# A change to a kernel

A Trainium2 kernel in raw Bass. Each change is traced through the code before it is run; then its result is given, and at the end why.

## The inputs

From the reference program:

~~~python
D_MODEL = 1024
BATCH = 1
SEQ = 256
DEPTH = 2
DEC_BATCH = 8
DEC_SEQ = 1
PAST_LEN = 2048
PAGE_SIZE = 128
N_EVEN = (DEPTH + 1) // 2
N_ODD = DEPTH // 2
MIX_WIDTH = D_MODEL
HG_HEADS = 4
HG_DK = 128
HG_DV = MIX_WIDTH // 2 // HG_HEADS
GLA_HEADS = 4
GLA_DV = MIX_WIDTH // 2 // GLA_HEADS
GLA_DK = GLA_DV // 2
GLA_RANK = 16
GLA_GATE_NORM = 16.0
ML_HEADS = 4
ML_DV = MIX_WIDTH // ML_HEADS
ML_DK = ML_DV // 2
CONV_W = 4
ML_QK = 2 * ML_HEADS * ML_DK
D_FF_DENSE = 2816
D_FF_EXPERT = 3584
N_EXPERTS = 8
TOP_K = 2
CHUNK = 64
EPS = 1e-5
ALPHA = (2.0 * DEPTH) ** 0.25
BETA = (8.0 * DEPTH) ** -0.25
EVEN_WIDTHS = (HG_HEADS * HG_DK, HG_HEADS * HG_DK, HG_HEADS * HG_DV, HG_HEADS * HG_DV,
               GLA_HEADS * GLA_DK, GLA_HEADS * GLA_DK, GLA_HEADS * GLA_DV, GLA_HEADS * GLA_DV,
               GLA_RANK)
EVEN_IN = (2 * HG_HEADS * HG_DK + 2 * HG_HEADS * HG_DV + 2 * GLA_HEADS * GLA_DK
           + 2 * GLA_HEADS * GLA_DV + GLA_RANK)
F32 = jnp.float32
~~~

The reference program's inputs, by name, type and shape:

~~~text
x_prompt: float32 [1, 256, 1024]
x_sample: float32 [8, 1, 1024]
state_hgrn: float32 [1, 8, 4, 128, 128]
state_gla: float32 [1, 8, 4, 64, 128]
state_mlstm_C: float32 [1, 8, 4, 128, 256]
state_mlstm_n: float32 [1, 8, 4, 128]
state_mlstm_m: float32 [1, 8, 4]
state_mlstm_conv: float32 [1, 8, 3, 1024]
w_in_even: float32 [1, 1024, 3600]
hg_lower_bounds: float32 [2, 512]
w_gk: float32 [1, 16, 256]
b_gk: float32 [1, 256]
gn_hg: float32 [1, 128]
gn_gla: float32 [1, 128]
w_out_even: float32 [1, 1024, 1024]
w1_dense: float32 [1, 1024, 2816]
w3_dense: float32 [1, 1024, 2816]
w2_dense: float32 [1, 2816, 1024]
w_in_odd: float32 [1, 1024, 3080]
b_gate_odd: float32 [1, 8]
conv_w: float32 [1, 4, 1024]
conv_b: float32 [1, 1024]
hn_w: float32 [1, 1024]
w_out_odd: float32 [1, 1024, 1024]
w_router: float32 [1, 1024, 8]
w1_moe: float32 [1, 8, 1024, 3584]
w3_moe: float32 [1, 8, 1024, 3584]
w2_moe: float32 [1, 8, 3584, 1024]
ln1_g: float32 [2, 1024]
ln1_b: float32 [2, 1024]
ln2_g: float32 [2, 1024]
ln2_b: float32 [2, 1024]
~~~

## The kernel

This version passes the check below. Parts that the changes do not touch are left out, as marked.

~~~python
import concourse.bass as bass
from concourse import mybir
from contextlib import ExitStack
import numpy as np
F32 = mybir.dt.float32
F32R = mybir.dt.float32r
I32 = mybir.dt.int32
U32 = mybir.dt.uint32
ALU = mybir.AluOpType
ACT = mybir.ActivationFunctionType
AX = mybir.AxisListType
P = 128
D = 1024
KD = D // P
NP_ = 256
NS = 8
N = NP_ + NS
# ... lines 18 to 30 left out
MH = 4
MDV = 256
ML_SCALE = 128 ** -0.5
# ... lines 34 to 59 left out
SAMPLES_BEHIND = [[], [0, 1], [2, 3], [4, 5], [6, 7]]
PAIRS = len(SAMPLES_BEHIND) - 1
# ... lines 62 to 75 left out
def bc(ap, shape):
    return ap.to_broadcast(list(shape))
def decoder_step(nc, A):
    ctx = ExitStack()
    with ctx:
        def sb(name, shape, dt=F32):
            return ctx.enter_context(nc.sbuf_tensor(name, shape, dt))
        def sem(name):
            return ctx.enter_context(nc.semaphore(name))
# ... lines 85 to 101 left out
        SQ = sb("SQ", [P, KD, N])
# ... lines 103 to 112 left out
        def vec_(n, i=0, w=1):
            a = VEC[n][0] + i
            return vec[:, a:a + w]
        ident, ones = con_("ident"), con_("ones")
        eps, one = con_("eps"), con_("one")
        cur = [0]
        def region(cols, rows=P):
            a = cur[0]
            cur[0] += cols
            assert cur[0] <= ARENA, cur[0]
            return arena[0:rows, a:a + cols]
# ... lines 124 to 134 left out
        S = region(KT * P).rearrange("p (j n) -> p j n", j=KT)
# ... lines 136 to 154 left out
        qk = region(KD * N).rearrange("p (j n) -> p j n", j=KD)
# ... lines 156 to 163 left out
        Cout = region(MH * 257).rearrange("p (h n) -> p h n", h=MH)
        acol = region(2 * MH).rearrange("p (s h) -> p s h", s=2)
# ... lines 166 to 172 stand in the diff
        bcrow = region(NP_ + 3 * NS, MH)
# ... lines 174 to 180 stand in the diff
        xtok = region(3 * D).rearrange("p (t n) -> p t n", t=3)
        sE = region(BLK)
# ... lines 183 to 207 left out
        state0_loaded, state1_loaded, conv_loaded = sem("state0_loaded"), sem("state1_loaded"), sem("conv_loaded")
        psum_ready = sem("psum_ready")
        bank_free = [sem(f"bank_free{b}") for b in range(8)]
        act_own, dve_own, pool_own = sem("act_own"), sem("dve_own"), sem("pool_own")
# ... lines 212 to 225 left out
        u_ready, conv_done, qk_ready, v1_ready, og_ready = (sem("u_ready"), sem("conv_done"), sem("qk_ready"),
                                                            sem("v1_ready"), sem("og_ready"))
        lgi_ready, lga_ready, lgl_ready, rows_ready, exprow_ready = (sem("lgi_ready"), sem("lga_ready"), sem("lgl_ready"),
                                                                     sem("rows_ready"), sem("exprow_ready"))
# ... lines 230 to 236 stand in the diff
                                                                         sem("sel_ready"), sem("jobs_ready"), sem("more_ready"))
        racc_ready = sem("racc_ready")
# ... lines 239 to 261 left out
        jobs = ["gr"] + [("z", i) for i in range(4)] + [("glag", 0), ("glag", 1)] + [("z", i) for i in range(4, 28)]
        jobs += [("kt", m) for m in range(KT // 2)] + [("vt", m) for m in range(HV // 2)] + [("vst", 0), ("vst", 1)]
        jobs += [("sc", 0), ("sc", 1), ("u0", 0), ("u1", 0), ("sc", 2), ("sc", 3), ("o", 0),
                 ("u0", 1), ("u1", 1)]
        for c in range(1, NC + 1):
            if c < NC - 1:
                jobs += [("u0", c + 1), ("u1", c + 1)]
            if c < NC:
                jobs += [("o", c)]
            for b in SAMPLES_BEHIND[c]:
                jobs += [("vb0", b), ("vb1", b)]
            if c >= 2:
                jobs += [("os", c - 2)]
        jobs += [("os", NC - 1)] + [("ss", h) for h in range(HV)] + [("mix", 0, j) for j in range(KD)] + [("mean", 0), ("var", 0)]
# ... lines 276 to 282 stand in the diff
            if h < MH:
                jobs += [("kt1", h), ("sc1", h), ("en", h)]
            for b in SAMPLES_BEHIND[h]:
                jobs += [("wb", b, 0), ("wb", b, 1)]
            if h == 0:
# ... lines 288 to 300 stand in the diff
        J = {n: i for i, n in enumerate(jobs)}
        NJOB = len(jobs)
        assert len(J) == NJOB
# ... lines 304 to 307 left out
        tiles += [(LS[("w13", f)], i, (n, f)) for f in range(FD) for i, n in enumerate(("h1", "h3"))]
        TIN1 = len(tiles)
        tiles += [(LS[("w_in1", i - i % 3)], i % 3, ("y", i)) for i in range(24)]
        TOUT1 = len(tiles)
# ... lines 312 to 315 left out
        def wait_slot_used(eng, load):
            if load in last_tile:
                eng.wait_ge(low_ready, last_tile[load] + 1)
            else:
                eng.wait_ge(psum_ready, J[("mix", 1, load - LS[("w2", 0)])] + 1)
        def see(eng, name):
            eng.wait_ge(psum_ready, J[name] + 1)
            return bank[J[name] % 8]
        def freed(name):
            return bank_free[J[name] % 8]
        class Own:
            def __init__(self, eng, s):
                self.eng, self.s, self.n = eng, s, 0
            def settle(self, ins):
                ins.then_inc(self.s, 1)
                self.n += 1
                self.eng.wait_ge(self.s, self.n)
            def start(self, ins):
                ins.then_inc(self.s, 1)
                self.n += 1
            def wait(self):
                self.eng.wait_ge(self.s, self.n)
# ... lines 338 to 370 left out
        def _(pe):
            at = [0]
            def job(name):
                assert jobs[at[0]] == name, (jobs[at[0]], name)
                n = at[0]
                at[0] += 1
                if n >= 8:
                    pe.wait_ge(bank_free[n % 8], n // 8)
                return bank[n % 8]
            def done(ins):
                ins.then_inc(psum_ready, 1)
# ... lines 382 to 385 left out
            def product(out, lhs, rhs, k):
                for c in range(k):
                    mm = pe.matmul(out, lhs(c), rhs(c), start=(c == 0), stop=(c == k - 1))
                return mm
# ... lines 390 to 393 left out
            def projection(first, last, stage):
                for g in range(first, last):
                    out = job(tiles[g][2])[:, 0:N]
                    pe.wait_ge(low_ready, g + 1)
                    for c in range(KD):
                        if g == first:
                            pe.wait_ge(xl_ready, KD * stage + c + 1)
                        w = slice(c * P, (c + 1) * P)
                        mm = split_product(out, whi[:, g % NSPLIT, w], wlo[:, g % NSPLIT, w], Xh[:, c, :], Xl[:, c, :],
                                           c == 0, c == KD - 1)
                    done(mm)
# ... lines 405 to 511 left out
            def layernorm(n, squares=True):
# ... lines 513 to 516 left out
                for k in range(KD):
                    pe.wait_ge(r_ready, KD * n + k + 1)
                    mm = pe.matmul(out[:, 0:N], ones, R[:, k, :], start=(k == 0), stop=(k == KD - 1))
                mm.then_inc(psum_ready, 1)
                out = job(("var", n)) if n < 3 else bank[1]
                for k in range(KD):
                    pe.wait_ge(sq_ready, KD * n + k + 1)
                    mm = pe.matmul(out[:, 0:N], ones, SQ[:, k, :], start=(k == 0), stop=(k == KD - 1))
                mm.then_inc(psum_ready, 1)
            pe.wait_ge(y_ready, HV)
            projection(TOUT0, T13, 1)
            layernorm(0)
            pe.wait_ge(x_ready, KD)
            projection(T13, TIN1, 2)
            for j in range(KD):
# ... lines 532 to 536 left out
                    mm = pe.matmul(out[:, 0:N], w[:, f * P:(f + 1) * P], hT[:, f, :], start=(f == 0), stop=(f == FD - 1))
                done(mm)
            layernorm(1)
# ... lines 540 to 546 stand in the diff
                for i in range(4):
                    mm = pe.transpose(out[:, i * P:(i + 1) * P], v1[:, 2 * m + i // 2, (i % 2) * P:(i % 2 + 1) * P], ident)
                done(mm)
            for m in range(2):
                out = job(("vs1", m))
                for i in range(4):
                    mm = pe.transpose(out[0:NS, i * P:(i + 1) * P], v1[:, 4 * m + i, NP_:N], ident)
                done(mm)
            def spread_two(h):
                for b in SAMPLES_BEHIND[h]:
# ... lines 557 to 570 stand in the diff
                mm = pe.transpose(out[:, s * MH:(s + 1) * MH], rows[:, 0, s * P:(s + 1) * P], ident[0:MH, 0:MH])
            done(mm)
            pe.wait_ge(exprow_ready, 1)
            pe.wait_ge(qk_ready, KD)
            picks = [bc(ident[0:MH, h:h + 1], [MH, P]) for h in range(MH)]
# ... lines 576 to 578 left out
            done(mm)
            for h in range(2):
                done(pe.matmul(job(("bc", h))[:, 0:NP_], picks[h], bcrow[:, 0:NP_], start=True, stop=True))
            for h in range(MH):
                q, k = qk[:, h, :], qk[:, MH + h, :]
# ... lines 584 to 586 left out
                done(mm)
                out = job(("sc1", h))
                pe.matmul(out[:, 0:NP_], k[:, 0:P], q[:, 0:NP_], start=True, stop=True)
                done(pe.matmul(out[:, NP_:NP_ + P], k[:, P:NP_], q[:, P:NP_], start=True, stop=True))
                done(pe.matmul(job(("en", h))[:, 0:NP_], picks[h], enrow, start=True, stop=True))
# ... lines 592 to 598 stand in the diff
                pr = Pr[:, h % 2, :]
                out = job(("num", h))
                for v in range(2):
                    c0 = h * MDV + v * P
                    pe.matmul(out[:, v * NP_:(v + 1) * NP_], vtok[:, 0, c0:c0 + P], pr[:, 0:NP_], start=True, stop=False)
                    mm = pe.matmul(out[:, v * NP_ + P:(v + 1) * NP_], vtok[:, 1, c0:c0 + P], pr[:, NP_:NP_ + P],
                                   start=False, stop=True)
                done(mm)
# ... lines 607 to 614 stand in the diff
                    pe.matmul(out[:, 0:MDV], kw[:, h % 2, s, :], vtok[:, s, h * MDV:(h + 1) * MDV],
                              start=(s == 0), stop=(s == 1))
                for s in range(2):
                    mm = pe.matmul(out[:, MDV:MDV + 1], kw[:, h % 2, s, :], one, start=(s == 0), stop=(s == 1))
                done(mm)
# ... lines 620 to 634 stand in the diff
            pe.wait_ge(x_ready, 3 * KD)
            for t, (t0, n) in enumerate(TT):
                done(product(job(("lg", t))[0:n, 0:NE], lambda c: X[:, c, t0:t0 + n], lambda c: wrout[:, c, :], KD))
            for t, (t0, n) in enumerate(TT):
                for a in range(2):
# ... lines 640 to 642 left out
                    done(mm)
            pe.wait_ge(sel_ready, 1)
            out = job("rank")
            for t in range(3):
                for s in range(t + 1):
                    mm = pe.matmul(out[:, t * NE:(t + 1) * NE], con_("before") if s == t else ones, sel[:, s, :],
                                   start=(s == 0), stop=(s == t))
            done(mm)
            done(product(job("count")[:, 0:NE], lambda c: ones, lambda c: sel[:, c, :], 3))
# ... lines 652 to 736 left out
        def _(act):
# ... lines 738 to 748 left out
            def round_input(src, k):
                A_(Xh[:, k, :], src[:, k, :], ACT.Copy).then_inc(xh_ready, 1)
            def round_tile(g):
                load, part, _ = tiles[g]
                act.wait_ge(slot_loaded[load % RING], 16 * (load // RING + 1))
                if g >= NSPLIT:
                    act.wait_ge(psum_ready, J[tiles[g - NSPLIT][2]] + 1)
                A_(whi[:, g % NSPLIT, :], ring[:, load % RING, part * D:(part + 1) * D], ACT.Copy).then_inc(high_ready, 1)
# ... lines 757 to 764 left out
            def take(name, out, func, n=N, rows=P, **kw):
                return A_(out, see(act, name)[0:rows, 0:n], func, **kw)
            take("gr", gr_sb, ACT.Copy, rows=RANK).then_inc(freed("gr"), 1)
            act.wait_ge(freed("gr"), 1)
            act.nop().then_inc(gr_ready, 1)
            for h in range(HG):
                round_tile(h + NSPLIT)
                take(("z", h), g0[:, h, :], ACT.Sigmoid).then_inc(sig_ready, 1)
                take(("z", h), k0[:, h, :], ACT.Sigmoid, scale=-1.0).then_inc(freed(("z", h)), 1)
            for h in range(HG):
                round_tile(4 + h + NSPLIT)
                take(("z", 4 + h), q0[:, h, :], ACT.Silu).then_inc(freed(("z", 4 + h)), 1)
            for h in range(HV):
                round_tile(8 + h + NSPLIT)
                take(("z", 8 + h), gate0[:, h, :], ACT.Silu).then_inc(freed(("z", 8 + h)), 1)
# ... lines 780 to 784 left out
            A_(glt[:, 1], glt[:, 1], ACT.Ln, bias=one).then_inc(gla_l_ready, 1)
            for j in range(GPAIR):
                round_tile(16 + j + NSPLIT)
                take(("z", 16 + j), k0[:, HG + j, :], ACT.Copy).then_inc(freed(("z", 16 + j)), 1)
            for j in range(GPAIR):
# ... lines 790 to 794 left out
                own.wait()
                act.nop().then_inc(freed(("z", 18 + j)), 1)
            for h in range(HG):
                round_tile(20 + h + NSPLIT)
                take(("z", 20 + h), v0[:, h, :], ACT.Copy).then_inc(freed(("z", 20 + h)), 1)
# ... lines 800 to 805 left out
            own.wait()
# ... lines 807 to 809 left out
            for h in range(HG, HV):
                round_tile(20 + h + NSPLIT)
                take(("z", 20 + h), v0[:, h, :], ACT.Copy).then_inc(freed(("z", 20 + h)), 1)
            for h in range(HV):
                act.wait_ge(freed(("z", 20 + h)), J[("z", 20 + h)] // 8 + 1)
# ... lines 815 to 820 left out
            for m in range(HV // 2):
                act.wait_ge(freed(("vt", m)), J[("vt", m)] // 8 + 1)
                act.nop().then_inc(vtok_ready, 1)
            for m in range(2):
                take(("vst", m), vsh[:, m * 512:(m + 1) * 512], ACT.Copy, n=512, rows=NS).then_inc(vsh_ready, 1)
            for c in range(NC):
                own.start(A_(o0[:, :, c * CH:(c + 1) * CH], see(act, ("o", c))[:, :].rearrange("p (h t) -> p h t", h=HV),
                             ACT.Copy))
                own.wait()
                act.nop().then_inc(freed(("o", c)), 1)
            for g in range(PAIRS):
                own.start(A_(o0[:, :, NP_ + 2 * g:NP_ + 2 * g + 2],
                             see(act, ("os", g))[:, 0:HV * 2].rearrange("p (h t) -> p h t", h=HV), ACT.Copy))
                own.wait()
                act.nop().then_inc(freed(("os", g)), 1)
            act.nop().then_inc(o_ready, 1)
            for h in range(HV):
                A_(SQ[:, h, :], o0[:, h, :], ACT.Square).then_inc(osq_ready, 1)
            for h in range(HV):
                take(("ss", h), SQ[:, h, :], ACT.Ln, scale=1.0 / P, bias=eps).then_inc(freed(("ss", h)), 1)
            for h in range(HV):
                act.wait_ge(freed(("ss", h)), J[("ss", h)] // 8 + 1)
                A_(SQ[:, h, :], SQ[:, h, :], ACT.Exp, scale=-0.5).then_inc(rms_ready, 1)
# ... lines 844 to 848 left out
            def layernorm(n):
                for k in range(KD):
                    if k % 2 == 0:
                        act.wait_ge(centred, KD // 2 * n + k // 2 + 1)
                    A_(SQ[:, k, :], R[:, k, :], ACT.Square).then_inc(sq_ready, 1)
# ... lines 854 to 856 left out
                else:
                    act.wait_ge(psum_ready, NJOB + 2)
# ... lines 859 to 862 left out
                A_(nm[:], nm[:], ACT.Exp, scale=-0.5).then_inc(rstd_ready, 1)
                for k in range(KD):
                    act.wait_ge(scaled, KD * n + k + 1)
                    A_(X[:, k, :], R[:, k, :], ACT.Identity, bias=vec_(LN_OF[n][1], k)).then_inc(x_ready, 1)
                    if n < 2:
                        A_(Xh[:, k, :], R[:, k, :], ACT.Identity, bias=vec_(LN_OF[n][1], k)).then_inc(xh_ready, 1)
            layernorm(0)
            for f in range(FD):
# ... lines 871 to 873 left out
                act.nop().then_inc(freed(("h1", f)), 1)
# ... lines 875 to 883 left out
            act.dma_start(n0, A["n0"]).then_inc(conv_loaded, 16)
            act.wait_ge(vtok_ready, HV // 2)
            act.dma_start(state[:, 0:8192], A["state1"]).then_inc(state1_loaded, 16)
# ... lines 887 to 889 left out
            A_(rows[:, 2, :], rows[:, 2, :], ACT.Ln, bias=one[0:MH]).then_inc(lga_ready, 1)
            def silu_qk(i):
                act.wait_ge(conv_done, i + 1)
                A_(qk[:, i, :], uc[:, i % 2, :], ACT.Silu).then_inc(qk_ready, 1)
            for i in range(KD):
# ... lines 895 to 897 left out
                take(("y", i), up[:, i, 3:3 + NP_], ACT.Copy, n=NP_).then_inc(u_ready, 1)
                own.start(A_(us[:, i, 3, :], see(act, ("y", i))[:, NP_:N], ACT.Copy))
                act.wait_ge(u_ready, i + 1)
                own.wait()
                act.nop().then_inc(freed(("y", i)), 1)
            for i in range(KD):
# ... lines 904 to 907 left out
                own.wait()
# ... lines 909 to 920 left out
            own.start(A_(bcrow[:, NP_ + 2 * NS:NP_ + 3 * NS], rows[:, 4, NP_:N], ACT.Exp, scale=-1.0))
            own.wait()
            act.nop().then_inc(exprow_ready, 1)
            act.wait_ge(qk_ready, KD)
            for m in range(4):
                for s in range(2):
                    own.start(A_(vtok[:, s, 2 * m * P:(2 * m + 2) * P].rearrange("p (j n) -> p j n", j=2),
                                 see(act, ("vt1", m))[:, :].rearrange("p (j s n) -> p j s n", j=2, s=2)[:, :, s, :],
                                 ACT.Copy))
                own.wait()
                act.nop().then_inc(freed(("vt1", m)), 1)
                act.nop().then_inc(vtok1_ready, 1)
            for m in range(2):
                take(("vs1", m), vsh[:, m * 512:(m + 1) * 512], ACT.Copy, n=512, rows=NS).then_inc(vsh1_ready, 1)
            own.settle(take("acol", acol.rearrange("p s h -> p (s h)"), ACT.Copy, n=2 * MH))
            act.nop().then_inc(freed("acol"), 1)
            def decays(h):
                act.wait_ge(arg_ready, h + 1)
                if h >= 2:
                    act.wait_ge(kw_ready, h - 1)
                own.start(A_(Dk[:, h % 2, 0:NP_], arg[:, h % 2, 0:NP_], ACT.Exp, bias=acol[:, 0, h:h + 1]))
# ... lines 942 to 970 stand in the diff
            A_(w12[:, 0, :], w12[:, 0, :], ACT.Exp).then_inc(route2, 1)
            for t, (t0, n) in enumerate(TT):
                for a in range(2):
                    own.settle(take(("xt", t, a), xtok[0:n, t, a * 512:(a + 1) * 512], ACT.Copy, n=512, rows=n))
# ... lines 975 to 978 left out
            def take_gathered(j):
                for a in range(2):
                    act.wait_ge(xg_psum, j * 2 + (a + 1))
                    A_(xgh[:, 4 * a:4 * a + 4, :].rearrange("p k n -> p (k n)"), bank[6 + a], ACT.Copy)\
                        .then_inc(xgh_ready, 1)
            def round_granule(j, g):
# ... lines 985 to 988 left out
                A_(whi[:, g % NSPLIT, :], ring[:, s % RING, (g % 3) * D:(g % 3 + 1) * D], ACT.Copy).then_inc(whi_ready, 1)
            def expert(j, last=False):
                for g in range(NSPLIT, GPJ):
# ... lines 992 to 996 left out
                    if g in TURNED_AT:
                        b = TURNED_AT[g]
                        act.wait_ge(t_psum, j * NBLK + (b + 1))
                        A_(hTh[:, b % 2].rearrange("p f n -> p (f n)"), bank[TURN_BANK[b]], ACT.Copy).then_inc(hTh_ready, 1)
                act.wait_ge(gt_psum, j + 1)
                A_(GT, bank[3][:, 0:N], ACT.Copy).then_inc(gt_ready, 1)
# ... lines 1003 to 1005 left out
                A_(yE[:, 0:BLK], bank[4], ACT.Copy).then_inc(yE_ready, 1)
# ... lines 1007 to 1010 left out
                A_(yE[:, BLK:D], bank[5], ACT.Copy).then_inc(yE_ready, 1)
# ... lines 1012 to 1022 left out
        def _(dve):
# ... lines 1024 to 1038 left out
            V.tensor_tensor(lbt[:, 0, :], vec_("lb0", 0, HG), vec_("lb1", 0, HG), ALU.subtract).then_inc(lb_diff_ready, 1)
# ... lines 1040 to 1042 left out
            for h in range(HG):
                dve.wait_ge(sig_ready, h + 1)
                own.start(V.tensor_scalar(g0[:, h, :], g0[:, h, :], lbt[:, 2, h:h + 1], lbt[:, 1, h:h + 1], ALU.mult, ALU.add))
                dve.wait_ge(freed(("z", h)), J[("z", h)] // 8 + 1)
                own.start(V.tensor_scalar(k0[:, h, :], k0[:, h, :], lbt[:, 2, h:h + 1], None, ALU.mult))
                own.wait()
# ... lines 1049 to 1069 left out
            dve.wait_ge(freed(("z", 19)), J[("z", 19)] // 8 + 1)
# ... lines 1071 to 1077 left out
            own.wait()
# ... lines 1079 to 1081 left out
            for m in range(KT // 2):
                own.settle(V.tensor_copy(ktok0[:, 2 * m:2 * m + 2].rearrange("p j a n -> p (j a n)"), see(dve, ("kt", m))[:, :]))
                dve.nop().then_inc(freed(("kt", m)), 1)
                dve.wait_ge(freed(("kt", m)), J[("kt", m)] // 8 + 1)
# ... lines 1086 to 1096 left out
            def probabilities(c):
# ... lines 1098 to 1102 left out
                dve.wait_ge(freed(("sc", c)), J[("sc", c)] // 8 + 1)
# ... lines 1104 to 1106 left out
            def advance(c):
# ... lines 1108 to 1116 left out
                if c < NC - 1:
                    if c:
                        dve.wait_ge(psum_ready, J[("o", c)] + 1)
# ... lines 1120 to 1127 left out
            for c in range(1, NC + 1):
# ... lines 1129 to 1132 left out
                for b in SAMPLES_BEHIND[c]:
# ... lines 1134 to 1140 left out
                    own.wait()
                    for nme in ("vb0", "vb1"):
                        dve.nop().then_inc(freed((nme, b)), 1)
                    V.tensor_tensor(S0[:, :, b, :], S0[:, :, b, :], Tmp, ALU.add).then_inc(snew_ready, 1)
                    dve.wait_ge(snew_ready, b + 1)
            dve.wait_ge(o_ready, 1)
            dve.wait_ge(freed(("z", 15)), J[("z", 15)] // 8 + 1)
# ... lines 1148 to 1160 left out
            def residual(n):
                for k in range(KD):
                    for g in SPLIT_IN[n][k]:
                        rest_of_tiles(g, g + 1)
                    V.scalar_tensor_tensor(out=R[:, k, :], in0=X[:, k, :], scalar=ALPHA, in1=see(dve, ("mix", n, k))[:, 0:N],
                                           op0=ALU.mult, op1=ALU.add).then_inc(r_ready, 1)
                    dve.wait_ge(r_ready, KD * n + k + 1)
                    dve.nop().then_inc(freed(("mix", n, k)), 1)
            def layernorm(n):
                if n < 3:
                    out = see(dve, ("mean", n))
                else:
                    dve.wait_ge(psum_ready, NJOB + 1)
# ... lines 1174 to 1177 left out
                for i in range(KD // 2):
                    r = R[:, 2 * i:2 * i + 2, :]
                    V.tensor_tensor(r, r, bc(nm[:].unsqueeze(1), [P, 2, N]), ALU.add).then_inc(centred, 1)
# ... lines 1181 to 1193 left out
            for f in range(FD):
                dve.wait_ge(silu_ready, f + 1)
                V.tensor_tensor(hT[:, f, :], sil[:, f % 2, :], see(dve, ("h3", f))[:, 0:N], ALU.mult).then_inc(h_ready, 1)
# ... lines 1197 to 1202 left out
            own.start(V.tensor_scalar(rows[:, 0, :], see(dve, "gi")[0:MH, 0:N], bgate[:, 0:1], None, ALU.add))
            own.start(V.tensor_scalar(rows[:, 1, :], see(dve, "gf")[0:MH, 0:N], bgate[:, 1:2], None, ALU.add))
            own.start(V.memset(up[:, :, 0:3], 0.0))
            own.wait()
            dve.nop().then_inc(freed("gi"), 1)
            dve.nop().then_inc(freed("gf"), 1)
            dve.nop().then_inc(lgi_ready, 1)
            dve.wait_ge(conv_loaded, 32)
            for i in range(KD):
                rest_of_tiles(TIN1 + 2 * i + NSPLIT, TIN1 + 2 * i + 2 + NSPLIT)
                dve.wait_ge(freed(("y", i)), J[("y", i)] // 8 + 1)
                if i >= 2:
                    dve.wait_ge(qk_ready, i - 1)
                for r in range(4):
                    w = vec_(f"convw{r}", i)
                    for out, src in ((uc[:, i % 2, 0:NP_], up[:, i, r:r + NP_]), (uc[:, i % 2, NP_:N], us[:, i, r, :])):
                        if r == 0:
                            ins = V.tensor_scalar(out, src, w, vec_("convb", i), ALU.mult, ALU.add)
                        else:
                            ins = V.scalar_tensor_tensor(out=out, in0=src, scalar=w, in1=out, op0=ALU.mult, op1=ALU.add)
                        own.start(ins)
# ... lines 1224 to 1229 stand in the diff
            pr = slice(0, NP_)
            sm = slice(NP_, N)
            own.settle(V.tensor_tensor_scan(rows[:, 2, pr], bc(one[0:MH], [MH, NP_]), rows[:, 1, pr], 0.0, ALU.mult, ALU.add))
            own.settle(V.tensor_tensor(lm, rows[:, 1, sm], m0[:], ALU.add))
# ... lines 1234 to 1238 left out
            own.start(V.tensor_tensor(rows[:, 4, pr], rows[:, 2, pr], rows[:, 3, pr], ALU.add))
            own.start(V.tensor_scalar(bcrow[:, 0:NP_], rows[:, 3, pr], -1.0, None, ALU.mult))
            own.wait()
# ... lines 1242 to 1249 stand in the diff
                m = see(dve, ("bc", h))
                own.start(V.tensor_tensor(arg[:, a, 0:P], m[:, 0:P], neg, ALU.add))
                own.start(V.tensor_copy(arg[:, a, P:NP_], m[:, P:NP_]))
                own.start(V.tensor_tensor(arg[:, a, NP_:384], m[:, P:NP_], neg, ALU.add))
# ... lines 1254 to 1276 stand in the diff
            arguments(0)
            arguments(1)
# ... lines 1279 to 1285 stand in the diff
                dve.wait_ge(decay_ready, h + 1)
                if h >= 2:
                    dve.wait_ge(psum_ready, J[("C", h - 2)] + 1)
                kt = see(dve, ("kt1", h))
                own.start(V.tensor_scalar(kw[:, a, 0, :], kt[:, 0:P], Dk[:, a, NP_ - 1:NP_], None, ALU.mult))
                own.start(V.tensor_scalar(kw[:, a, 1, :], kt[:, P:2 * P], Dk[:, a, 383:384], None, ALU.mult))
                own.start(V.scalar_tensor_tensor(out=Pr[:, a, :], in0=see(dve, ("sc1", h))[:, 0:384], scalar=ML_SCALE,
                                                 in1=Dk[:, a, :], op0=ALU.mult, op1=ALU.mult))
                own.wait()
# ... lines 1295 to 1298 left out
                if h == 0:
                    qn = see(dve, "qn")[:, 0:MH * NS].rearrange("p (h b) -> p h b", h=MH)
                    own.settle(V.tensor_scalar(dens, qn, -1.0, None, ALU.mult))
# ... lines 1302 to 1309 stand in the diff
                own.settle(V.tensor_tensor(t1, t1, see(dve, ("en", h))[:, 0:NP_], ALU.max))
                own.settle(V.reciprocal(t2, t1))
                own.settle(V.tensor_tensor(h1[:, 2 * h:2 * h + 2, 0:NP_],
                                           see(dve, ("num", h))[:, :].rearrange("p (v n) -> p v n", v=2),
# ... lines 1314 to 1325 stand in the diff
                hh = h1[:, 2 * h:2 * h + 2, :]
                own.settle(V.tensor_tensor(hh, hh, bc(nm[:].unsqueeze(1), [P, 2, N]), ALU.add))
                dve.nop().then_inc(hc_ready, 1)
            dve.wait_ge(og_ready, 1)
            for h in range(MH):
# ... lines 1331 to 1337 stand in the diff
                dve.nop().then_inc(y1_ready, 1)
                if h:
# ... lines 1340 to 1347 left out
            own.wait()
            for t, (t0, n) in enumerate(TT):
                own.settle(V.tensor_copy(L[0:n, t, :], see(dve, ("lg", t))[0:n, 0:NE]))
# ... lines 1351 to 1355 left out
            own.wait()
# ... lines 1357 to 1384 left out
            own.wait()
# ... lines 1386 to 1389 left out
            own.wait()
# ... lines 1391 to 1393 left out
            def selection(j):
                V.tensor_copy(crank.unsqueeze(2), jrank[:, :, bass.ds(j, 1)]).then_inc(racc_ready, 1)
                V.tensor_copy(cgate.unsqueeze(2), jgate[:, :, bass.ds(j, 1)]).then_inc(racc_ready, 1)
# ... lines 1397 to 1422 left out
            def expert(j, last=False):
# ... lines 1424 to 1443 left out
                for k in range(KD):
# ... lines 1445 to 1447 left out
                    V.tensor_tensor(R[:, k, :], R[:, k, :], bank[SCATTER_BANK[k]][:, 0:N], ALU.add).then_inc(sc_added, 1)
# ... lines 1449 to 1459 left out
        def _(pool):
            Pv = nc.gpsimd
            for j in range(GPAIR):
                Pv.memset(q0[GLA_DK:P, HG + 2 * j, :], 0.0).then_inc(q_zeroed, 1)
                Pv.memset(q0[0:GLA_DK, HG + 2 * j + 1, :], 0.0).then_inc(q_zeroed, 1)
# ... lines 1465 to 1468 left out
            for j in range(KT):
                Pv.tensor_tensor(S0[:, j], S0[:, j], bc(as0[:, j].unsqueeze(2), [P, NS, P]), ALU.mult).then_inc(pool_own, 1)
# ... lines 1471 to 1478 left out
            pool.wait_ge(freed(("y", KD - 1)), J[("y", KD - 1)] // 8 + 1)
            pool.wait_ge(conv_loaded, 32)
            with nc.allow_non_contiguous_dma(reason="three columns of each row"):
                pool.dma_start(A["o_convp"], up[:, :, NP_:NP_ + 3]).then_inc(stored1, 16)
                pool.dma_start(A["o_convs"], us[:, :, 1:4, :].rearrange("p j r b -> p j (r b)")).then_inc(stored1, 16)
                pool.wait_ge(rows_ready, 1)
# ... lines 1485 to 1496 stand in the diff
            pool.wait_ge(cnew_ready, NS)
            pool.dma_start(A["o_Cs"], state[:, 0:8192]).then_inc(stored, 16)
# ... lines 1499 to 1503 left out
_OUT = {
    "o_y": (P, KD, N), "o_state0p": (P, KT, P), "o_state0s": (P, KT * NS * P), "o_convp": (P, KD, 3),
    "o_convs": (P, KD, 3 * NS), "o_m": (MH, 1 + NS), "o_Cp": (P, MH, MDV + 1), "o_ns": (P, MH, NS),
    "o_Cs": (P, MH * NS * MDV),
# ... lines 1508 to 1599 left out
~~~

## The check

Each version is built for the chip and then run in the instruction-level simulator with its race detector on. The run must end, and the outputs must be finite and agree with the reference within bounds. A version can fail by a data race, a semaphore race, a deadlock, NaN or inf, wrong values, a read of memory that it has not written, or a refusal by the build. The simulator fills memory that was never written with NaN and refuses most reads of bytes that still belong to an earlier tile.

## Change 1, to the kernel above

~~~diff
--- before.py
+++ after.py
@@ -166,7 +166,8 @@
         fwb = region(MH * 3 * NS).rearrange("p (h w b) -> p h w b", h=MH, w=3)
         n0 = region(MH * NS).rearrange("p (h b) -> p h b", h=MH)
         ki = region(MH * NS).rearrange("p (h b) -> p h b", h=MH)
-        qns = region(MH * NS).rearrange("p (h b) -> p h b", h=MH)
+        qns = region(2 * MH * NS).rearrange("p (i h b) -> p i h b", i=2, h=MH)
+        kv = region(MH * 2 * NS).rearrange("p (h v b) -> p h v b", h=MH, v=2)
         qs = region(MH * NS).rearrange("p (h b) -> p h b", h=MH)
         dens = region(MH * NS).rearrange("p (h b) -> p h b", h=MH)
         rows = region(5 * N, MH).rearrange("p (i n) -> p i n", i=5)
@@ -174,7 +175,8 @@
         enrow = region(NP_, MH)
         lm = region(NS, MH)
         v1 = SQ
-        Tm1 = SQ[:, 0:4, 0:256]
+        hsq = qk
+        kvb = [SQ[:, 0:4, 0:MDV], SQ[:, 4:8, 0:MDV]]
         Cs = state[:, 0:8192].rearrange("p (h b n) -> p h b n", h=MH, b=NS)
         h1 = R
         cur[0] = 0
@@ -230,7 +232,8 @@
         acol_ready, arg_ready, decay_ready, p1_ready = sem("acol_ready"), sem("arg_ready"), sem("decay_ready"), sem("p1_ready")
         kw_ready, h1_ready, vtok1_ready = sem("kw_ready"), sem("h1_ready"), sem("vtok1_ready")
         vsh1_ready, vs1_ready = sem("vsh1_ready"), sem("vs1_ready")
-        fwb_ready, qn_ready, cdec_ready, cnew_ready = sem("fwb_ready"), sem("qn_ready"), sem("cdec_ready"), sem("cnew_ready")
+        fwb_ready, qn_ready, kv_ready, cnew_ready = sem("fwb_ready"), sem("qn_ready"), sem("kv_ready"), sem("cnew_ready")
+        qs_ready = sem("qs_ready")
         cout_ready, hs_ready = sem("cout_ready"), sem("hs_ready")
         hc_ready, hsq_ready, hstd_ready, y1_ready = sem("hc_ready"), sem("hsq_ready"), sem("hstd_ready"), sem("y1_ready")
         xtok_ready, route1, route2, sel_ready, jobs_ready, more_ready = (sem("xtok_ready"), sem("route1"), sem("route2"),
@@ -276,7 +279,9 @@
         for f in range(FD):
             jobs += [("h1", f), ("h3", f)]
         jobs += [("mix", 1, j) for j in range(KD)] + [("mean", 1), ("var", 1)]
-        jobs += ["gi", "gf"] + [("y", i) for i in range(24)]
+        jobs += ["gi", "gf"] + [("y", i) for i in range(20)]
+        for g in range(PAIRS):
+            jobs += [("y", 20 + g), ("ns", g)]
         jobs += [("vt1", m) for m in range(4)] + [("vs1", 0), ("vs1", 1)] + ["acol"]
         jobs += ["fw", ("bc", 0), ("bc", 1)]
         for h in range(MH + 1):
@@ -288,13 +293,10 @@
                 jobs += ["qn"]
             if h < MH:
                 jobs += [("num", h), ("den", h)]
-            if h >= 2:
-                jobs += [("ns", h - 2)]
             if h < MH:
                 jobs += [("C", h)]
             if h + 2 < MH:
                 jobs += [("bc", h + 2)]
-        jobs += [("ns", MH - 1)]
         jobs += [("hm", h) for h in range(MH)] + [("hv", h) for h in range(MH)]
         jobs += [("mix", 2, j) for j in range(KD)] + [("mean", 2), ("var", 2)]
         jobs += [("lg", t) for t in range(3)] + [("xt", t, a) for t in range(3) for a in range(2)] + ["rank", "count"]
@@ -540,7 +542,17 @@
             pe.wait_ge(x_ready, 2 * KD)
             for i, nme in enumerate(["gi", "gf"]):
                 done(product(job(nme)[0:MH, 0:N], lambda c: wgate[:, c, i * MH:(i + 1) * MH], lambda c: X[:, c, :], KD))
-            projection(TIN1, TOUT1, 3)
+            projection(TIN1, TIN1 + 20, 3)
+            pe.wait_ge(state1_loaded, 16)
+            pe.wait_ge(qs_ready, 1)
+            for g in range(PAIRS):
+                projection(TIN1 + 20 + g, TIN1 + 21 + g, 3)
+                out = job(("ns", g))
+                for b in (2 * g, 2 * g + 1):
+                    for i in range(2 * MH):
+                        mm = pe.matmul(out[:, 2 * i + b % 2:2 * i + b % 2 + 1], Cs[:, i // 2, b, (i % 2) * P:(i % 2 + 1) * P],
+                                       qs[:, i // 2, b:b + 1], start=True, stop=True)
+                done(mm)
             for m in range(4):
                 pe.wait_ge(v1_ready, 2 * m + 2)
                 out = job(("vt1", m))
@@ -557,14 +569,6 @@
                     pe.wait_ge(vs1_ready, 2)
                     for i in range(2):
                         spread(job(("wb", b, i)), b, lambda v: v[:, i * 512:(i + 1) * 512])
-            def sample_numerators(g):
-                out = job(("ns", g))
-                for b in (2 * g, 2 * g + 1):
-                    pe.wait_ge(cnew_ready, b + 1)
-                    for i in range(2 * MH):
-                        mm = pe.matmul(out[:, 2 * i + b % 2:2 * i + b % 2 + 1], Cs[:, i // 2, b, (i % 2) * P:(i % 2 + 1) * P],
-                                       qs[:, i // 2, b:b + 1], start=True, stop=True)
-                done(mm)
             pe.wait_ge(rows_ready, 1)
             out = job("acol")
             for s in range(2):
@@ -592,7 +596,7 @@
                 spread_two(h)
                 if h == 0:
                     pe.wait_ge(qn_ready, 1)
-                    done(pe.matmul(job("qn")[:, 0:MH * NS], ones, qns, start=True, stop=True))
+                    done(pe.matmul(job("qn")[:, 0:2 * MH * NS], ones, qns, start=True, stop=True))
                 pe.wait_ge(p1_ready, h + 1)
                 if h == 0:
                     pe.wait_ge(vtok1_ready, 4)
@@ -607,8 +611,6 @@
                 out = job(("den", h))
                 pe.matmul(out[:, 0:NP_], ones, pr[:, 0:NP_], start=True, stop=False)
                 done(pe.matmul(out[:, P:NP_], ones, pr[:, NP_:NP_ + P], start=False, stop=True))
-                if h >= 2:
-                    sample_numerators(h - 2)
                 pe.wait_ge(kw_ready, h + 1)
                 out = job(("C", h))
                 for s in range(2):
@@ -620,15 +622,13 @@
                 if h + 2 < MH:
                     done(pe.matmul(job(("bc", h + 2))[:, 0:NP_], picks[h + 2], bcrow[:, 0:NP_], start=True, stop=True))
             spread_two(MH)
-            sample_numerators(PAIRS - 2)
-            sample_numerators(PAIRS - 1)
             pe.wait_ge(h1_ready, MH)
             pe.wait_ge(hs_ready, 1)
             for h in range(MH):
                 done(product(job(("hm", h))[:, 0:N], lambda c: ones, lambda c: h1[:, 2 * h + c, :], 2))
             for h in range(MH):
                 pe.wait_ge(hsq_ready, h + 1)
-                done(product(job(("hv", h))[:, 0:N], lambda c: ones, lambda c: SQ[:, 2 * h + c, :], 2))
+                done(product(job(("hv", h))[:, 0:N], lambda c: ones, lambda c: hsq[:, 2 * h + c, :], 2))
             pe.wait_ge(y1_ready, MH)
             projection(TOUT1, NT, 4)
             layernorm(2)
@@ -942,29 +942,44 @@
                 own.start(A_(Dk[:, h % 2, NP_:384], arg[:, h % 2, NP_:384], ACT.Exp, bias=acol[:, 1, h:h + 1]))
                 own.wait()
                 act.nop().then_inc(decay_ready, 1)
+            def outer_products(h):
+                for b in SAMPLES_BEHIND[h]:
+                    if b >= 2:
+                        act.wait_ge(cnew_ready, b - 1)
+                    for i in range(2):
+                        wb = see(act, ("wb", b, i))
+                        for n in range(2):
+                            own.start(A_(kvb[b % 2][:, 2 * i + n, :], wb[:, n * MDV:(n + 1) * MDV], ACT.Copy,
+                                         scale=ki[:, 2 * i + n, b:b + 1]))
+                        own.wait()
+                        act.nop().then_inc(freed(("wb", b, i)), 1)
+                    act.nop().then_inc(kv_ready, 1)
             decays(0)
             decays(1)
             for h in range(MH):
+                outer_products(h)
                 own.settle(take(("C", h), Cout[:, h, :], ACT.Copy, n=257))
                 act.nop().then_inc(freed(("C", h)), 1)
                 act.nop().then_inc(cout_ready, 1)
                 if h + 2 < MH:
                     decays(h + 2)
+            outer_products(MH)
             act.wait_ge(hc_ready, 4)
             for h in range(MH):
-                own.settle(A_(SQ[:, 2 * h:2 * h + 2, :], h1[:, 2 * h:2 * h + 2, :], ACT.Square))
+                own.settle(A_(hsq[:, 2 * h:2 * h + 2, :], h1[:, 2 * h:2 * h + 2, :], ACT.Square))
                 act.nop().then_inc(hsq_ready, 1)
             for h in range(MH):
-                take(("hv", h), SQ[:, 2 * h, :], ACT.Ln, scale=1.0 / MDV, bias=eps).then_inc(freed(("hv", h)), 1)
+                take(("hv", h), hsq[:, 2 * h, :], ACT.Ln, scale=1.0 / MDV, bias=eps).then_inc(freed(("hv", h)), 1)
             for h in range(MH):
                 act.wait_ge(freed(("hv", h)), J[("hv", h)] // 8 + 1)
-                A_(SQ[:, 2 * h, :], SQ[:, 2 * h, :], ACT.Exp, scale=-0.5).then_inc(hstd_ready, 1)
+                A_(hsq[:, 2 * h, :], hsq[:, 2 * h, :], ACT.Exp, scale=-0.5).then_inc(hstd_ready, 1)
             for h in range(MH):
                 act.wait_ge(y1_ready, h + 1)
                 round_input(og, 2 * h)
                 round_input(og, 2 * h + 1)
             for g in range(TOUT1 + NSPLIT, NT):
                 round_tile(g)
+            act.wait_ge(cnew_ready, NS)
             layernorm(2)
             act.wait_ge(stored1, 16 * 5)
             act.wait_ge(route1, 1)
@@ -1224,6 +1239,9 @@
                     own.wait()
                 dve.nop().then_inc(conv_done, 1)
             rest_of_tiles(TIN1 + 2 * KD + NSPLIT, TIN1 + 2 * KD + NSPLIT + 2)
+            dve.wait_ge(qk_ready, MH)
+            V.tensor_scalar(qs, qk[:, 0:MH, NP_:N], ML_SCALE, None, ALU.mult).then_inc(qs_ready, 1)
+            dve.wait_ge(qs_ready, 1)
             own.settle(V.tensor_scalar(rows[:, 3, :], rows[:, 1, :], 0.0, None, ALU.min))
             dve.wait_ge(lga_ready, 1)
             own.settle(V.tensor_tensor(rows[:, 1, :], rows[:, 3, :], rows[:, 2, :], ALU.subtract))
@@ -1242,8 +1260,13 @@
             dve.nop().then_inc(rows_ready, 1)
             dve.nop().then_inc(lgl_ready, 1)
             rest_of_tiles(TIN1 + 2 * KD + NSPLIT + 2, TOUT1 + NSPLIT)
+            for g in range(PAIRS):
+                ns = see(dve, ("ns", g))[:, 0:MH * 4].rearrange("p (h v b) -> p h v b", h=MH, v=2)
+                for v in range(2):
+                    own.start(V.tensor_copy(h1[:, v:KD:2, NP_ + 2 * g:NP_ + 2 * g + 2], ns[:, :, v, :]))
+                own.wait()
+                dve.nop().then_inc(freed(("ns", g)), 1)
             dve.wait_ge(qk_ready, KD)
-            own.start(V.tensor_scalar(qs, qk[:, 0:MH, NP_:N], ML_SCALE, None, ALU.mult))
             split_values("vs1", vsh1_ready, vs1_ready)
             def arguments(h):
                 a, neg = h % 2, con_("neg")
@@ -1254,23 +1277,6 @@
                 own.wait()
                 dve.nop().then_inc(freed(("bc", h)), 1)
                 dve.nop().then_inc(arg_ready, 1)
-            def update_samples(h):
-                for b in SAMPLES_BEHIND[h]:
-                    dve.wait_ge(cdec_ready, 1)
-                    for i in range(2):
-                        own.settle(V.tensor_tensor(Tm1[:, 2 * i:2 * i + 2, :],
-                                                   see(dve, ("wb", b, i))[:, :].rearrange("p (h n) -> p h n", h=2),
-                                                   bc(ki[:, 2 * i:2 * i + 2, b:b + 1], [P, 2, MDV]), ALU.mult))
-                        dve.nop().then_inc(freed(("wb", b, i)), 1)
-                    V.tensor_tensor(Cs[:, :, b, :], Cs[:, :, b, :], Tm1, ALU.add).then_inc(cnew_ready, 1)
-                    dve.wait_ge(cnew_ready, b + 1)
-            def divide_samples(g):
-                ns = see(dve, ("ns", g))[:, 0:MH * 4].rearrange("p (h v b) -> p h v b", h=MH, v=2)
-                for v in range(2):
-                    own.start(V.tensor_tensor(h1[:, v:KD:2, NP_ + 2 * g:NP_ + 2 * g + 2], ns[:, :, v, :],
-                                              dens[:, :, 2 * g:2 * g + 2], ALU.mult))
-                own.wait()
-                dve.nop().then_inc(freed(("ns", g)), 1)
             own.settle(V.tensor_copy(fwb.rearrange("p h w b -> p (h w b)"), see(dve, "fw")[:, 0:MH * 3 * NS]))
             dve.nop().then_inc(freed("fw"), 1)
             dve.nop().then_inc(fwb_ready, 1)
@@ -1279,7 +1285,9 @@
             own.settle(V.tensor_tensor(ki, qk[:, MH:2 * MH, NP_:N], fwb[:, :, 0, :], ALU.mult))
             own.settle(V.tensor_tensor(n0, n0, fwb[:, :, 1, :], ALU.mult))
             own.settle(V.tensor_tensor(n0, n0, ki, ALU.add))
-            own.settle(V.tensor_tensor(qns, n0, qs, ALU.mult))
+            own.start(V.tensor_tensor(qns[:, 0], n0, qs, ALU.mult))
+            own.start(V.tensor_tensor(qns[:, 1], ki, qs, ALU.mult))
+            own.wait()
             dve.nop().then_inc(qn_ready, 1)
             for h in range(MH):
                 a = h % 2
@@ -1302,8 +1310,16 @@
                     own.settle(V.tensor_tensor(dens, dens, qn, ALU.max))
                     own.settle(V.tensor_tensor(dens, dens, fwb[:, :, 2, :], ALU.max))
                     own.settle(V.reciprocal(dens, dens))
+                    def over_v(t):
+                        return bc(t.unsqueeze(2), [P, MH, 2, NS])
+                    hs = h1[:, :, NP_:N].rearrange("p (h v) b -> p h v b", v=2)
+                    kq = see(dve, "qn")[:, MH * NS:2 * MH * NS].rearrange("p (h b) -> p h b", h=MH)
+                    own.start(V.tensor_tensor(kv, v1[:, :, NP_:N].rearrange("p (h v) b -> p h v b", v=2), over_v(kq), ALU.mult))
+                    own.settle(V.tensor_tensor(hs, hs, over_v(fwb[:, :, 1, :]), ALU.mult))
                     dve.nop().then_inc(freed("qn"), 1)
-                update_samples(h)
+                    own.settle(V.tensor_tensor(hs, hs, kv, ALU.add))
+                    own.settle(V.tensor_tensor(hs, hs, over_v(dens), ALU.mult))
+                    dve.nop().then_inc(hs_ready, 1)
                 t1, t2 = arg[:, a, 0:NP_], nm[:, 0:NP_]
                 own.settle(V.tensor_scalar(t1, see(dve, ("den", h))[:, 0:NP_], -1.0, None, ALU.mult))
                 own.settle(V.tensor_tensor(t1, t1, see(dve, ("den", h))[:, 0:NP_], ALU.max))
@@ -1314,12 +1330,6 @@
                                            bc(t2.unsqueeze(1), [P, 2, NP_]), ALU.mult))
                 for s_ in (freed(("den", h)), freed(("en", h)), freed(("num", h)), h1_ready):
                     dve.nop().then_inc(s_, 1)
-                if h >= 2:
-                    divide_samples(h - 2)
-            update_samples(MH)
-            divide_samples(PAIRS - 2)
-            divide_samples(PAIRS - 1)
-            dve.nop().then_inc(hs_ready, 1)
             for h in range(MH):
                 own.settle(V.tensor_scalar(nm[:], see(dve, ("hm", h))[:, 0:N], -1.0 / MDV, None, ALU.mult))
                 dve.nop().then_inc(freed(("hm", h)), 1)
@@ -1331,7 +1341,7 @@
                 dve.wait_ge(hstd_ready, h + 1)
                 for v in range(2):
                     own.settle(V.scalar_tensor_tensor(out=h1[:, 2 * h + v, :], in0=h1[:, 2 * h + v, :],
-                                                      scalar=vec_("hn", 2 * h + v), in1=SQ[:, 2 * h, :],
+                                                      scalar=vec_("hn", 2 * h + v), in1=hsq[:, 2 * h, :],
                                                       op0=ALU.mult, op1=ALU.mult))
                 own.settle(V.tensor_tensor(og[:, 2 * h:2 * h + 2, :], og[:, 2 * h:2 * h + 2, :],
                                            h1[:, 2 * h:2 * h + 2, :], ALU.mult))
@@ -1485,12 +1495,15 @@
                 pool.dma_start(A["o_m"], rows[:, 4, NP_ - 1:N]).then_inc(stored1, 16)
             pool.wait_ge(state1_loaded, 16)
             pool.wait_ge(fwb_ready, 1)
+            pool.wait_ge(psum_ready, J[("ns", PAIRS - 1)] + 1)
             for h in range(MH):
                 Pv.tensor_tensor(Cs[:, h], Cs[:, h], bc(fwb[:, h, 1, :].unsqueeze(2), [P, NS, MDV]), ALU.mult)\
                     .then_inc(pool_own, 1)
                 n += 1
             pool.wait_ge(pool_own, n)
-            pool.nop().then_inc(cdec_ready, 1)
+            for b in range(NS):
+                pool.wait_ge(kv_ready, b + 1)
+                Pv.tensor_tensor(Cs[:, :, b, :], Cs[:, :, b, :], kvb[b % 2], ALU.add).then_inc(cnew_ready, 1)
             pool.wait_ge(cout_ready, MH)
             pool.dma_start(A["o_Cp"], Cout).then_inc(stored1, 16)
             pool.dma_start(A["o_ns"], n0).then_inc(stored1, 16)
~~~

### Trace

**Step 1, the hunks in order.**
- Regions: `qns` doubles to 64 columns, `kv` adds 64, which moves `qs` and later regions by 96 columns.
- Aliases: `Tm1` goes; `hsq = qk`; `kvb` is two SQ halves, columns 0:256.
- Semaphores: `cdec_ready` out; `kv_ready` and `qs_ready` in.
- Jobs: each `("ns", g)` now follows `("y", 20 + g)`; the later places are removed.
- PE: projection is split; numerators read the old `Cs`; `qn` is 64 columns wide; `hv` reads `hsq`.
- ACT: `outer_products` consumes the `wb` banks; norm squares go to `hsq`; a `cnew_ready` wait precedes `layernorm(2)`.
- DVE: `qs` moves earlier; `ns` is copied into `h1`; sample output is formed at h = 0; update and divide blocks go.
- Pool: waits for `ns3`, decays `Cs`, adds `kvb[b % 2]`, incrementing `cnew_ready`.

**Step 2, PE job order.** `job` asserts the name. Call y0 position 0. Then y19 = 19, y20 = 20, ns0 = 21, y21 = 22, ns1 = 23, y22 = 24, ns2 = 25, y23 = 26, ns3 = 27, vt1 = 28..31, vs1 = 32, 33, acol = 34, fw = 35, bc0 = 36, bc1 = 37. The code calls `projection(TIN1 + 20 + g, TIN1 + 21 + g, 3)` and then `job(("ns", g))`, in the same order. Four `ns` jobs are removed and four added, so NJOB and every bank from `hm` onward are unchanged.

**Step 3, can the early numerators block the projection?** PE waits `qs_ready` 1 after y19. DVE supplies it after `qk_ready` 4, which needs y0..y3 and their convolutions. The preceding `rest_of_tiles` ends at TIN1 + 18 + NSPLIT; its rounding waits lie on tiles NSPLIT back, at most y17, and PE reaches those before waiting. DVE then runs the gate rows and `rest_of_tiles(..., TOUT1 + NSPLIT)`, whose last rounding needs y23. Does y23 need a bank that DVE has yet to free? Position 26 needs 18 (y18), and ns3 at 27 needs y19, both freed by ACT. The first to need an `ns` bank is vt1 1 at 29, which needs ns0. DVE frees ns0 once y23 is done, so the chain moves. vt1 3 needs ns1, vs1 1 needs ns2 and fw needs ns3, all freed in that same DVE loop before it waits for vs1 or fw.

**Step 4, old state and its overwriting.** PE waits `state1_loaded` 16, and `qs` is complete through `qs_ready`. Each numerator matmul has `start=True` on its own column. The Trainium skill's PSUM page says that start clears bits rather than data, so the sixteen finished columns survive. Could Pool scale `Cs` too early? `pool.wait_ge(psum_ready, J[("ns", PAIRS - 1)] + 1)` closes that, since matmuls complete in order.

**Step 5, R as the holder of h1.** The `ns` copies write `h1[:, v:KD:2, 256 + 2g : 258 + 2g]`; for g = 0, 256:258, for g = 3, 262:264. Together they fill eight tiles and eight columns. Earlier ACT reads of R fed X and Xh, which PE had to await through `x_ready` and `xl_ready` before these jobs. Prompt columns are disjoint, and `hs` is read only after each copy has settled.

**Step 6, sample arithmetic and operands.** Now h = (f·C_old q + v·(ki·q)) / den. `qn` columns 0:32 carry n·q and 32:64 carry ki·q. Head and v order agrees: tile 2h + v. `kv` has one PSUM input (`kq`) and one SBUF input, which is within the PSUM rule. The `kv` start and the `hs` settle share `own`, so that settle covers both before `freed("qn")` and before the add. `dens` is already reciprocal. `v1` was written by ACT; PE waited on `v1_ready` up to 8, and DVE comes after the `qn` product.

**Step 7, SQ under kvb.** Does ACT overwrite values still needed? `kvb` covers columns 0:256 only, while `kv` reads 256:264. PE's vt1 transposes read 0:256, and they precede the first `wb`, which ACT awaits. `ki` reaches ACT by order: PE waits `qn_ready` at h = 0, and the first `wb` is at h = 1. The multiply layout matches the old one: i = 0 gives heads 0, 1 and i = 1 gives heads 2, 3, each 256 wide. A `[128,1]` scale is a stated ACTIVATE operand; whether Copy takes it is not spelled out by the Trainium skill, beyond its mention of special operand handling.

**Step 8, the two-buffer handoff.** b = 0 and b = 1 write freely. b = 2 waits `cnew_ready` 1, so Pool's read of `kvb[0]` is done; b = 3 waits 2; b = 7 waits 6. `kv_ready` rises after `own.wait()`. Pool adds after `pool_own` n, each over a distinct b. The `Cs` store waits for 8, and ACT waits for 8 before `layernorm(2)` writes SQ.

**Step 9, ACT now releases `wb`: a circular wait?** Renumber from kt1 0 = 0: qn 3, num 4, den 5, C 6, bc2 7; h = 1: kt1 8, sc1 9, en 10, wb 11..14, num 15, den 16, C 17, bc3 18; h = 2: kt1 19, sc1 20, en 21, wb 22..25, num 26, den 27, C 28. ACT takes C0, does `decays(2)`, then wb 11..14. The call to `arguments(2)` is left out, but bc2 is issued before those wb jobs and kt1/sc1 of h = 1 also precede them. kt1 at 19 needs wb 11 free, which outer_products(1) gives. wb 25 needs C1 (17), taken before `decays(3)`. bc3 needs en 10 from DVE, as in the unmoved old positions. h = 3: kt1 29, sc1 30, en 31, wb 32..35, num 36, needing C2 (28), which ACT takes before outer_products(3). Last, wb 39..42 are consumed by outer_products(4). Pool's `cnew_ready` needs only ns3, fwb and `kv_ready`. No cycle appears.

**Step 10, qk as squares.** ACT writes `hsq` after `hc_ready` 4, thus after PE's kt1 and sc1 reads and DVE's `ki` read. The Ln into `hsq` waits for the `hv` product, and DVE reads `hsq` after `hstd_ready`. Later regions overlap the arena; visible xtok writes come after `layernorm(2)`. Region sizes and some Pool lines are left out, so ARENA cannot be totalled.

**Step 11, removed waits.** `cdec_ready` has no consumer left. `hs_ready` rises once and PE waits 1. `n0` is stored after `cout_ready`, behind `qn_ready`.

**Step 12, forecast.** No fault was found. The riskiest new access is the reuse of `kvb` in SQ, closed by `act.wait_ge(cnew_ready, b - 1)` and the wait for NS before `layernorm(2)`. Residual risk lies in the unseen ARENA total and in operand checks. The version is expected to pass.

Verdict before the run: it passes the check (chance of passing: 82 in 100).

### Result

The version passed the check.

## Why change 1 passed

A near version failed with a data race:

~~~text
RaceCondition: Single-core race (core 0)
WRITE(SQ) without proper synchronization with prior op READ(SQ) which is Pool instruction #31, but this WRITE is only synchronized with Pool instructions through #30.
Prior Instruction I-11276 :  PL TensorTensor wait:S[kv_ready]>=7 out=[dt.float32@state_set+1536:[[8256, 128], [2048, 4], [1, 256]]] in=[dt.float32@state_set+1536:[[8256, 128], [2048, 4], [1, 256]], dt.float32@SQ_set:[[2112, 128], [264, 4], [1, 256]]] op=AluOpType.add  update:S[cnew_ready]++1
[cut]
~~~

From that version to this one:

~~~diff
--- before.py
+++ after.py
@@ -176,4 +176,5 @@
         lm = region(NS, MH)
         v1 = SQ
+        hsq = qk
         kvb = [SQ[:, 0:4, 0:MDV], SQ[:, 4:8, 0:MDV]]
         Cs = state[:, 0:8192].rearrange("p (h b n) -> p h b n", h=MH, b=NS)
@@ -628,5 +629,5 @@
             for h in range(MH):
                 pe.wait_ge(hsq_ready, h + 1)
-                done(product(job(("hv", h))[:, 0:N], lambda c: ones, lambda c: SQ[:, 2 * h + c, :], 2))
+                done(product(job(("hv", h))[:, 0:N], lambda c: ones, lambda c: hsq[:, 2 * h + c, :], 2))
             pe.wait_ge(y1_ready, MH)
             projection(TOUT1, NT, 4)
@@ -966,11 +967,11 @@
             act.wait_ge(hc_ready, 4)
             for h in range(MH):
-                own.settle(A_(SQ[:, 2 * h:2 * h + 2, :], h1[:, 2 * h:2 * h + 2, :], ACT.Square))
+                own.settle(A_(hsq[:, 2 * h:2 * h + 2, :], h1[:, 2 * h:2 * h + 2, :], ACT.Square))
                 act.nop().then_inc(hsq_ready, 1)
             for h in range(MH):
-                take(("hv", h), SQ[:, 2 * h, :], ACT.Ln, scale=1.0 / MDV, bias=eps).then_inc(freed(("hv", h)), 1)
+                take(("hv", h), hsq[:, 2 * h, :], ACT.Ln, scale=1.0 / MDV, bias=eps).then_inc(freed(("hv", h)), 1)
             for h in range(MH):
                 act.wait_ge(freed(("hv", h)), J[("hv", h)] // 8 + 1)
-                A_(SQ[:, 2 * h, :], SQ[:, 2 * h, :], ACT.Exp, scale=-0.5).then_inc(hstd_ready, 1)
+                A_(hsq[:, 2 * h, :], hsq[:, 2 * h, :], ACT.Exp, scale=-0.5).then_inc(hstd_ready, 1)
             for h in range(MH):
                 act.wait_ge(y1_ready, h + 1)
@@ -979,4 +980,5 @@
             for g in range(TOUT1 + NSPLIT, NT):
                 round_tile(g)
+            act.wait_ge(cnew_ready, NS)
             layernorm(2)
             act.wait_ge(stored1, 16 * 5)
@@ -1340,5 +1342,5 @@
                 for v in range(2):
                     own.settle(V.scalar_tensor_tensor(out=h1[:, 2 * h + v, :], in0=h1[:, 2 * h + v, :],
-                                                      scalar=vec_("hn", 2 * h + v), in1=SQ[:, 2 * h, :],
+                                                      scalar=vec_("hn", 2 * h + v), in1=hsq[:, 2 * h, :],
                                                       op0=ALU.mult, op1=ALU.mult))
                 own.settle(V.tensor_tensor(og[:, 2 * h:2 * h + 2, :], og[:, 2 * h:2 * h + 2, :],
~~~

Pool now adds samples from `kvb`, both halves of which lie in SQ, while ACT goes on to the head norm. ACT's own wait, `act.wait_ge(cnew_ready, b - 1)`, ends at 6 when b = 7, so only the adds of b = 0..5 are ordered before what follows. `hc_ready` does not help: through the freed `wb` banks the `hm` jobs depend on Pool's adds of b = 0..3 at most, not on those of b = 6 and 7.

The near version squared into `SQ[:, 2 * h:2 * h + 2, :]` right there. Its message names the Pool add that waits `kv_ready` for 7, which is b = 6 and reads `kvb[0]`; ordering reached #30 (b = 5), not #31. The write is likely the Square of head 0, into SQ tiles 0 and 1.

Here `hsq = qk` moves the squares to a buffer whose `kt1`, `sc1` and `ki` readers finished before `hc_ready` 4, and `act.wait_ge(cnew_ready, NS)` holds ACT's next SQ write, in `layernorm(2)`, until all eight adds are done. The rule comes from the message and code: a write needs a wait covering the last reader, and the in-loop wait trails by two samples. That the NS wait alone is needed is not run.

On a chip. No chip run of this version is shown, and a pass in the simulator leaves that open.

The trace in hindsight. The forecast was right. Steps 8 and 10 decided it: step 8 gives the last in-loop wait as 6 and the wait for 8 before `layernorm(2)`, and step 10 clears qk as the place of the squares. Neither says outright that squares left in SQ would race with the add of b = 6.

Step 9 is false in "Pool's `cnew_ready` needs only ns3, fwb and `kv_ready`": the printed Pool code also waits `rows_ready` 1 and `state1_loaded` 16 first. Both come earlier, so no cycle follows. Its slot numbers recount correctly.

Step 9 leans on an unseen `arguments(2)` call, and step 3 on unseen frees by ACT. The pass settles, for the checker, the ARENA total and the per-partition scale on Copy.

To carry over. When a two-buffer handoff between engines borrows a larger tensor, take the producer's last in-loop wait, count which final reads it leaves uncovered, and check every later write to that tensor for a wait on the full count.
